# A change to a kernel

A Trainium2 kernel in Tile. Each change is traced through the code before it is run; then its result is given, and at the end why.

## The inputs

From the reference program:

~~~python
D_MODEL = 1024
BATCH = 1
SEQ = 256
DEPTH = 2
GRID_W = 64
CTX_LEN = 256
EPS = 1e-6
DIFF_HEADS = 6
DIFF_DH = 64
DIFF_QK = DIFF_HEADS * 2 * DIFF_DH
DIFF_V = DIFF_HEADS * 2 * DIFF_DH
FOURIER_GROUPS = 4
FOURIER_GC = 64
FOURIER_W = FOURIER_GROUPS * FOURIER_GC
EVEN_IN = 2 * DIFF_QK + DIFF_V + FOURIER_W
EVEN_MIX = DIFF_V + FOURIER_W
Q_BLOCK = 128
ROPE_BASE = 10000.0
ROPE_PAIRS = DIFF_DH // 4
CHUNK = 128
SGU_GROUPS = 8
SGU_GC = 128
SGU_W = SGU_GROUPS * SGU_GC
ODD_IN = 2 * SGU_W
PEER_HEADS = 8
N_KEYS = 128
N_EXPERTS = N_KEYS * N_KEYS
PEER_TOPK = 16
PEER_DQ = 256
PEER_HALF = PEER_DQ // 2
PEER_BLOCK = 128
N_EVEN = (DEPTH + 1) // 2
N_ODD = DEPTH // 2
kernel_name = 'hybrid_diffattn_fourier_sgu_peer_dit'
_drawn_inputs = setup_inputs
def setup_inputs(seed: int = 0) -> dict:
    key = jax.random.key(seed)
    ks = jax.random.split(key, 24)
    D = D_MODEL
    def nrm(k, shape, s):
        return jax.random.normal(k, shape, jnp.float32) * s
    return {
        'x': nrm(ks[0], (BATCH, SEQ, D), 1.0),
        'c': nrm(ks[1], (BATCH, D), 1.0),
        'ctx': nrm(ks[2], (BATCH, CTX_LEN, D), 1.0),
        'c_ctx': nrm(ks[3], (D,), 1.0),
        'ada_w': nrm(ks[4], (DEPTH, D, 6 * D), 0.5 * D ** -0.5),
        'ada_b': nrm(ks[5], (DEPTH, 6 * D), 0.02),
        'norm1_g': 1.0 + nrm(ks[6], (DEPTH, D), 0.02),
        'norm2_g': 1.0 + nrm(ks[7], (DEPTH, D), 0.02),
        'final_g': 1.0 + nrm(ks[8], (D,), 0.02),
        'even_w_in': nrm(ks[9], (N_EVEN, D, EVEN_IN), D ** -0.5),
        'even_w_out': nrm(ks[10], (N_EVEN, EVEN_MIX, D), EVEN_MIX ** -0.5),
        'diff_lambda': nrm(ks[11], (N_EVEN, 4, DIFF_DH), 0.1),
        'diff_norm_g': 1.0 + nrm(ks[12], (N_EVEN, 2 * DIFF_DH), 0.02),
        'odd_w_in': nrm(ks[13], (N_ODD, D, ODD_IN), D ** -0.5),
        'odd_b_in': nrm(ks[14], (N_ODD, ODD_IN), 0.02),
        'sgu_norm_g': 1.0 + nrm(ks[15], (N_ODD, SGU_W), 0.02),
        'sgu_w': nrm(ks[16], (N_ODD, SGU_GROUPS, CHUNK, CHUNK), 0.5 * CHUNK ** -0.5),
        'sgu_b': 1.0 + nrm(ks[17], (N_ODD, SGU_GROUPS, CHUNK), 0.02),
        'odd_w_out': nrm(ks[18], (N_ODD, SGU_W, D), SGU_W ** -0.5),
        'peer_wq': nrm(ks[19], (DEPTH, D, PEER_HEADS * PEER_DQ), D ** -0.5),
        'peer_keys': nrm(ks[20], (DEPTH, PEER_HEADS, 2, N_KEYS, PEER_HALF), PEER_HALF ** -0.5),
        'peer_u': nrm(ks[21], (DEPTH, N_EXPERTS, D), D ** -0.5),
        'peer_v': nrm(ks[22], (DEPTH, N_EXPERTS, D), 0.5),
    }
def setup_inputs(seed=0):
    import zlib
    import numpy as np
    out = dict(_drawn_inputs(seed))
    spreads = {}
    factors = {'norm1_g': 4.394,
     'norm2_g': 9.095,
     'final_g': 9.051,
     'diff_norm_g': 6.034,
     'odd_b_in': 7.672,
     'sgu_norm_g': 50.073,
     'sgu_b': 26.782}
    for name, (base, spread) in spreads.items():
        noise = np.random.default_rng([zlib.crc32(name.encode()), seed]).standard_normal(out[name].shape)
        drawn = base * np.exp(spread * noise) if base else spread * noise
        out[name] = jnp.asarray(drawn.astype(out[name].dtype))
    for name, factor in factors.items():
        out[name] = (out[name] * factor).astype(out[name].dtype)
    return out
~~~

## The kernel

This version passes the check below. Parts that the changes do not touch are left out, as marked.

~~~python
import math
from contextlib import ExitStack
import numpy as np
import concourse.bass as bass
import concourse.tile as tile
from concourse import mybir
from concourse._compat import with_exitstack
F32 = mybir.dt.float32
F32R = mybir.dt.float32r
F16 = mybir.dt.float16
I32 = mybir.dt.int32
U32 = mybir.dt.uint32
AF = mybir.ActivationFunctionType
OP = mybir.AluOpType
AX = mybir.AxisListType
PSUM = bass.MemoryType.PSUM
P = 128
D = 1024
KT = 8
T = 256
EPS = 1e-6
NEG = -3.0e38
LAM_INIT = 0.8 - 0.6 * math.exp(0.0)
C_NORM = 0
C_ADAB = C_NORM + 5 * 8
C_HEADG = C_ADAB + 2 * 48
C_BU = C_HEADG + 1
C_SGUG = C_BU + 8
C_END = C_SGUG + 8
K_PERM = 0
K_COS = K_PERM + 128
K_SIN = K_COS + 256
K_DFT = K_SIN + 256
K_CH = K_DFT + 1024
K_IOTA = K_CH + 256
K_END = K_IOTA + 128
K_ID = K_END
RAW_BUFS = 4
HL_BUFS = 3
AHEAD = 2
POOL_KT = 5
TB = 4
GSCALE = 16384.0
class Stream:
    def __init__(self, nc, raw_pool, hl_pool):
        self.nc = nc
        self.raw_pool, self.hl_pool = raw_pool, hl_pool
        self.specs = []
        self.raw = {}
        self.hl = {}
        self.loaded = 0
        self.freed = 0
        self.gone = set()
        self.next_split = 0
        self.pos = 0
        self.pool_kt = POOL_KT
    def add(self, src, n, kind):
        for i in range(n):
            self.specs.append((src[i], kind))
    def load(self):
        while self.loaded < len(self.specs) and self.loaded < self.freed + RAW_BUFS:
            t = self.raw_pool.tile([P, 1024], F32, name="raw")
            self.nc.sync.dma_start(t, self.specs[self.loaded][0])
            self.raw[self.loaded] = t
            self.loaded += 1
    def _free(self, n):
        self.gone.add(n)
        while self.freed in self.gone:
            self.gone.remove(self.freed)
            self.freed += 1
        self.load()
    def _split(self, n):
        nc = self.nc
        raw = self.raw.pop(n)
        hi = self.hl_pool.tile([P, KT, P], F32R, name="whi")
        lo = self.hl_pool.tile([P, KT, P], F32R, name="wlo")
        r = raw.rearrange("p (k c) -> p k c", k=KT)
        nc.scalar.activation(hi, r, AF.Copy)
        hf = hi.bitcast(F32)
        a = self.pool_kt
        nc.gpsimd.tensor_tensor(lo[:, :a], r[:, :a], hf[:, :a], op=OP.subtract)
        if a < KT:
            nc.vector.tensor_tensor(lo[:, a:], r[:, a:], hf[:, a:], op=OP.subtract)
        self.hl[n] = (hi, lo)
        self._free(n)
    def ahead(self):
        self.load()
        while self.next_split < len(self.specs) and len(self.hl) < AHEAD:
            n = self.next_split
            if n >= self.loaded:
                return
            self.next_split += 1
            if self.specs[n][1] == "split":
                self._split(n)
    def next(self):
        n = self.pos
        assert self.specs[n][1] == "split"
        if n not in self.hl:
            self.ahead()
        self.pos += 1
        return self.hl.pop(n)
    def next_raw(self):
        n = self.pos
        assert self.specs[n][1] == "raw"
        self.load()
        self.pos += 1
        return n, self.raw.pop(n)
@with_exitstack
def trunk(ctx, tc, a, out):
    nc = tc.nc
    ctx.enter_context(tc.manual_schedule())
    stat = ctx.enter_context(tc.tile_pool(name="stat", bufs=1))
    raws = ctx.enter_context(tc.tile_pool(name="raws", bufs=RAW_BUFS))
    hls = ctx.enter_context(tc.tile_pool(name="hls", bufs=HL_BUFS))
    ps = ctx.enter_context(tc.tile_pool(name="ps", bufs=2, space=PSUM))
    V, A_, G = nc.vector, nc.scalar, nc.gpsimd
    def mmb():
        return ps.tile([P, 512], F32, name="mm", bufs=2)
    def gb():
        return ps.tile([P, 512], F32, name="gg", bufs=2)
    def accb():
        return ps.tile([P, 512], F32, name="acc", bufs=4)
    S = Stream(nc, raws, hls)
    S.add(a["ada0h"], 16, "split")
    S.add(a["w_in_v"], 6, "split")
    for h in range(6):
        S.add(a["w_in_k"][h:h + 1], 1, "split")
        S.add(a["w_in_q"][h:h + 1], 1, "split")
    S.add(a["w_in_f"], 2, "split")
    S.add(a["w_out0"], 8, "split")
    def peer_specs(l):
        for i in range(2):
            S.add(a[f"wq{l}"][8 * i:8 * i + 8], 8, "split")
            S.add(a[f"keys{l}"][i:i + 1], 1, "raw")
        S.add(a[f"eu{l}"], 128, "split")
        for i in range(128):
            S.add(a[f"ev{l}"][i:i + 1], 1, "split")
    peer_specs(0)
    S.add(a["o_in_v"], 8, "split")
    S.add(a["o_in_u"], 8, "split")
    S.add(a["sgu_wT"], 1, "raw")
    S.add(a["w_out1"], 8, "split")
    peer_specs(1)
    cT = stat.tile([P, KT, 2], F32, name="cT")
    A_.dma_start(cT, a["cT"])
    cols = stat.tile([P, C_END], F32, name="cols")
    x = stat.tile([P, KT, T], F32, name="x")
    ident = stat.tile([P, P], F32, name="ident")
    ones = stat.tile([P, 1], F32, name="ones")
    rep = stat.tile([P, P, TB], F16, name="rep")
    V.memset(ones, 1.0)
    mhalf = stat.tile([P, 2], F32, name="mhalf")
    V.memset(mhalf, -0.5)
    S.load()
    mod = stat.tile([P, 2, 48], F32, name="mod")
    sc1 = stat.tile([P, 8], F32, name="sc1")
    thi = stat.tile([P, KT, T], F32R, name="thi")
    tlo = stat.tile([P, KT, T], F32R, name="tlo")
    def ncol(i, n=1):
        return cols[:, i:i + n]
    cs = stat.tile([P, KT, 2], F32, name="cs")
    A_.activation(cs, cT, AF.Silu)
    def mm3(o, whi, wlo, xhi, xlo, start, stop):
        nc.tensor.matmul(o, lhsT=whi, rhs=xhi, start=start, stop=False)
        nc.tensor.matmul(o, lhsT=whi, rhs=xlo, start=False, stop=False)
        nc.tensor.matmul(o, lhsT=wlo, rhs=xhi, start=False, stop=stop)
    def lin(o, unit, xhi, xlo, order=range(KT)):
        whi, wlo = unit
        for j, k in enumerate(order):
            mm3(o, whi[:, k, :], wlo[:, k, :], xhi[:, k, :], xlo[:, k, :], j == 0, j == KT - 1)
    def wide(outs, units, acts):
        parts = [get() for get in units]
        for i0 in range(0, len(outs), 2):
            for half, (whi, wlo) in enumerate(parts):
                for i in range(i0, i0 + 2):
                    o, (th, tl) = outs[i], acts[i]
                    for k in range(4):
                        kk = half * 4 + k
                        wh = whi[:, 2 * k:2 * k + 2, :].rearrange("p a c -> p (a c)")
                        wl = wlo[:, 2 * k:2 * k + 2, :].rearrange("p a c -> p (a c)")
                        nc.tensor.matmul(o, lhsT=th[:, kk, :], rhs=wh, start=kk == 0 and i % 2 == 0,
                                         stop=False, skip_group_check=True)
                        nc.tensor.matmul(o, lhsT=th[:, kk, :], rhs=wl, start=False, stop=False,
                                         skip_group_check=True)
                        nc.tensor.matmul(o, lhsT=tl[:, kk, :], rhs=wh, start=False,
                                         stop=kk == 7 and i % 2 == 1, skip_group_check=True)
    def sums(p, sq, first, last):
        for tt in range(2):
            nc.tensor.matmul(p[:, tt:tt + 1], lhsT=sq[:, tt * P:(tt + 1) * P], rhs=ones,
                             start=first and tt == 0, stop=last and tt == 1, skip_group_check=True)
    def inv_rms(pool, p, width):
        m = pool.tile([P, 4], F32, name="ir")
        V.tensor_scalar(m[:, 0:2], p[:, 0:2], 1.0 / width, EPS, op0=OP.mult, op1=OP.add)
        G.tensor_tensor(m[:, 2:4], m[:, 0:2], mhalf, op=OP.pow)
        return m[:, 2:4]
    def spread(r):
        p = gb()
        for tt in range(2):
            nc.tensor.matmul(p[:, tt * P:(tt + 1) * P], lhsT=r[:, tt:tt + 1].to_broadcast([P, P]), rhs=ident,
                             start=True, stop=True)
        return p[:, :T]
    class Norm:
        def __init__(self, pool, src, scale=None):
            self.pool, self.src, self.late, self.n, self.scale = pool, src, [], 0, scale
            self.p = gb()
            self.xs = pool.tile([P, KT, T], F32, name="xs", bufs=1) if scale is not None else None
        def feed(self, k, lag=0):
            sq = self.pool.tile([P, T], F32, name="sq", bufs=3)
            A_.activation(sq, self.src[:, k, :], AF.Square)
            if self.xs is not None:
                V.tensor_scalar(self.xs[:, k, :], self.src[:, k, :], self.scale[:, k:k + 1], None, op0=OP.mult)
            self.late.append(sq)
            self.drain(lag)
        def drain(self, lag=0):
            while len(self.late) > lag:
                sums(self.p, self.late.pop(0), self.n == 0, self.n == KT - 1)
                self.n += 1
        def rstd(self):
            self.drain()
            return spread(inv_rms(self.pool, self.p, D))
        def apply(self, shift, hi, lo):
            r = self.rstd()
            rs = self.pool.tile([P, T], F32, name="rq", bufs=1)
            A_.activation(rs, r, AF.Copy)
            for k in range(KT):
                t = self.pool.tile([P, T], F32, name="nt", bufs=4)
                if k in (2, 4, 6):
                    G.tensor_tensor(t, self.xs[:, k, :], rs, op=OP.mult)
                else:
                    V.tensor_tensor(t, self.xs[:, k, :], r, op=OP.mult)
                A_.activation(hi[:, k, :], t, AF.Identity, bias=shift[:, k:k + 1])
                V.scalar_tensor_tensor(lo[:, k, :], t, shift[:, k:k + 1], hi[:, k, :].bitcast(F32),
                                       op0=OP.add, op1=OP.subtract)
    class Ada:
        def __init__(self, pool, bufs, lag, src, layer, first, acc, copy=None):
            self.pool, self.bufs, self.lag = pool, bufs, lag
            self.src, self.layer, self.first, self.acc, self.copy = src, layer, first, acc, copy
            self.tiles, self.loaded, self.n, self.due, self.part = {}, 0, 0, [], None
            self.load(bufs)
        def load(self, upto):
            while self.loaded < min(upto, self.src.shape[0]):
                t = self.pool.tile([P, 512], F32, name="ada", bufs=self.bufs)
                nc.sync.dma_start(t, self.src[self.loaded])
                self.tiles[self.loaded] = t
                self.loaded += 1
        def step(self, n=1):
            for _ in range(n):
                if self.n >= self.src.shape[0]:
                    return
                chunk, k = divmod(self.n, KT)
                u = self.tiles.pop(self.n)
                if self.copy:
                    self.column()
                elif k == 4:
                    self.cols()
                if k == 0:
                    self.ac = self.acc()
                    V.tensor_scalar(self.ac, u, cs[:, k, 0:1], None, op0=OP.mult)
                else:
                    V.scalar_tensor_tensor(self.ac, u, cs[:, k, 0:1], self.ac, op0=OP.mult, op1=OP.add)
                if k == KT - 1:
                    self.due += [(self.first + 4 * chunk + c, self.ac[:, c * P:(c + 1) * P]) for c in range(4)]
                self.n += 1
                self.load(self.n + self.bufs - self.lag)
        def put(self, p, o, n):
            V.tensor_tensor(mod[:, self.layer, o:o + n], p[:, :n], ncol(C_ADAB + self.layer * 48 + o, n), op=OP.add)
        def column(self):
            if self.part:
                o, am = self.part
                p = gb()
                nc.tensor.matmul(p[:, 0:1], lhsT=am, rhs=ones, start=True, stop=True)
                self.put(p, o, 1)
                self.part = None
            if self.due:
                o, ac = self.due.pop(0)
                self.part = o, self.copy()
                A_.activation(self.part[1], ac, AF.Copy)
        def cols(self):
            while self.copy and (self.part or self.due):
                self.column()
            while self.due:
                p = gb()
                o = self.due[0][0]
                for c in range(4):
                    nc.tensor.matmul(p[:, c:c + 1], lhsT=self.due.pop(0)[1], rhs=ones, start=True, stop=True)
                self.put(p, o, 4)
    def mod_scale(o, sc, g):
        V.scalar_tensor_tensor(o, sc, 1.0, g, op0=OP.add, op1=OP.mult)
    def split_to(hi, lo, src):
        A_.activation(hi, src, AF.Copy)
        V.tensor_tensor(lo, src, hi.bitcast(F32), op=OP.subtract)
    def residual(nrm, d, p, gate):
        V.scalar_tensor_tensor(x[:, d, :], p, gate, x[:, d, :], op0=OP.mult, op1=OP.add)
        nrm.feed(d, lag=2)
    with ExitStack() as mx:
        hst = ExitStack()
        hp = hst.enter_context(tc.tile_pool(name="m0h", bufs=1, side="right"))
        chi = hp.tile([P, KT, T], F32R, name="chi")
        clo = hp.tile([P, KT, T], F32R, name="clo")
        big = mx.enter_context(tc.tile_pool(name="m0", bufs=1))
        cst = big.tile([P, K_END], F32, name="cst")
        vt = big.tile([P, 4, 768], F32, name="vt")
        ft = big.tile([P, 2, 256], F32, name="ft")
        mhi = big.tile([P, KT, T], F32R, name="mhi")
        mlo = big.tile([P, KT, T], F32R, name="mlo")
        lamb = big.tile([P, 256], F32, name="lamb")
        ob = big.tile([P, 6, T], F32, name="ob")
        hg = big.tile([P, 1], F32, name="hg")
        with tc.tile_pool(name="m0n", bufs=2) as npl:
            xc = npl.tile([P, KT, T], F32, name="xc", bufs=1)
            A_.dma_start(xc, a["ctxT"])
            A_.dma_start(cols, a["cols"])
            A_.dma_start(ident, a["consts"][:, K_ID:])
            csr = npl.tile([P, KT, 4], F32R, name="csr", bufs=1)
            A_.activation(csr[:, :, 0:2], cs, AF.Copy)
            V.tensor_tensor(csr[:, :, 2:4], cs, csr[:, :, 0:2].bitcast(F32), op=OP.subtract)
            xn = npl.tile([P, KT, T], F32, name="xn", bufs=1)
            A_.dma_start(xn, a["xT"])
            nc0, nx0 = Norm(npl, xc), Norm(npl, xn)
            pa = [accb() for _ in range(4)]
            S.pool_kt = 3
            for i in range(16):
                v, k = divmod(i, KT)
                unit = S.next()
                S.ahead()
                for c in range(2):
                    for j in range(2):
                        rhs = unit[j].rearrange("p a b -> p (a b)")[:, c * 512:c * 512 + 512]
                        nc.tensor.matmul(pa[2 * v + c][0:4, :], lhsT=csr[:, k, :], rhs=rhs,
                                         start=k == 0 and j == 0, stop=k == KT - 1 and j == 1)
                if i < 8:
                    nc0.feed(k)
                else:
                    if i == 8:
                        rc = nc0.rstd()
                    if i == 13:
                        A_.dma_start(cst, a["consts"][:, :K_END])
                        A_.dma_start(lamb, a["lam"].to_broadcast([P, 256]))
                        ada0 = Ada(big, 7, 3, a["ada0t"][:48], 0, 16,
                                   lambda: big.tile([P, 512], F32, name="acca", bufs=2))
                        A_.dma_start(x, a["xT"])
                    V.tensor_tensor(xc[:, k, :], xc[:, k, :], rc, op=OP.mult)
                    nx0.feed(k)
            S.pool_kt = POOL_KT
            rx = nx0.rstd()
            ar = npl.tile([4, 2048], F32, name="ar", bufs=1)
            pt = mmb()
            for i in range(4):
                if i % 2:
                    A_.activation(ar[:, i * 512:i * 512 + 512], pa[i][0:4, :], AF.Copy)
                else:
                    V.tensor_copy(ar[:, i * 512:i * 512 + 512], pa[i][0:4, :])
            for c in range(16):
                nc.tensor.transpose(pt[:, 4 * c:4 * c + 4], ar[:, c * P:(c + 1) * P], ident[0:4, 0:4])
            pv = pt[:, :64].rearrange("p (c m) -> p c m", m=4)
            modc = npl.tile([P, 2, 16], F32, name="modc", bufs=1)
            sc1c = npl.tile([P, 8], F32, name="sc1c", bufs=1)
            for j, dst, sc, src, hi, lo in ((1, modc[:, 0, :], sc1c, xc, chi, clo),
                                            (0, mod[:, 0, 0:16], sc1, xn, thi, tlo)):
                V.tensor_tensor(modc[:, 1, :], pv[:, :, j], ncol(C_ADAB, 16), op=OP.add)
                V.tensor_tensor(dst, pv[:, :, 2 + j], modc[:, 1, :], op=OP.add)
                mod_scale(sc, dst[:, 8:16], ncol(C_NORM, 8))
                if j == 0:
                    for k in range(KT):
                        V.tensor_tensor(xn[:, k, :], xn[:, k, :], rx, op=OP.mult)
                for k in range(KT):
                    h = npl.tile([P, T], F32, name="nh", bufs=3)
                    V.tensor_scalar(h, src[:, k, :], sc[:, k:k + 1], dst[:, k:k + 1], op0=OP.mult, op1=OP.add)
                    A_.activation(hi[:, k, :], h, AF.Copy)
                    (G if k % 2 else V).tensor_tensor(lo[:, k, :], h, hi[:, k, :].bitcast(F32), op=OP.subtract)
        tmp = mx.enter_context(tc.tile_pool(name="m0t", bufs=2))
        acts = ([(chi[:, :, i * P:(i + 1) * P], clo[:, :, i * P:(i + 1) * P]) for i in range(2)]
                + [(thi[:, :, i * P:(i + 1) * P], tlo[:, :, i * P:(i + 1) * P]) for i in range(2)])
        def unit():
            u = S.next()
            S.ahead()
            return u
        for c in range(3):
            banks = [accb() for _ in range(2)]
            ada0.step(3)
            wide([banks[i // 2][:, (i % 2) * 256:(i % 2) * 256 + 256] for i in range(4)], [unit, unit], acts)
            ada0.step(3)
            for i in range(4):
                A_.activation(vt[:, i, c * 256:(c + 1) * 256],
                              banks[i // 2][:, (i % 2) * 256:(i % 2) * 256 + 256], AF.Copy)
        V.tensor_copy(rep, cst[:, K_IOTA:K_IOTA + P][:, :, None].to_broadcast([P, P, TB]))
        lw = big.tile([P, 4], F32, name="lw")
        lt = big.tile([P, 64], F32, name="lt")
        for j in range(2):
            V.scalar_tensor_tensor(lt, lamb[:, 128 * j:128 * j + 64], 1.0,
                                   lamb[:, 128 * j + 64:128 * j + 128],
                                   op0=OP.mult, op1=OP.mult, accum_out=lw[:, j:j + 1])
        A_.activation(lw[:, 0:2], lw[:, 0:2], AF.Exp)
        V.tensor_tensor(lw[:, 2:3], lw[:, 0:1], lw[:, 1:2], op=OP.subtract)
        V.tensor_scalar(lw[:, 3:4], lw[:, 2:3], LAM_INIT, -1.0, op0=OP.add, op1=OP.mult)
        nlam = lw[:, 3:4]
        V.tensor_scalar(hg, ncol(C_HEADG), 1.0 - LAM_INIT, None, op0=OP.mult)
        def rope_a(src_ps):
            s = tmp.tile([P, T], F32, name="rs")
            A_.activation(s, src_ps, AF.Copy)
            return s
        def rope_b(s, dst):
            p = gb()
            nc.tensor.matmul(p[:, :T], lhsT=cst[:, K_PERM:K_PERM + P], rhs=s, start=True, stop=True)
            m = tmp.tile([P, T], F32, name="rm")
            V.tensor_tensor(m, p[:, :T], cst[:, K_SIN:K_SIN + T], op=OP.mult)
            c = tmp.tile([P, T], F32, name="rc")
            G.tensor_tensor(c, s, cst[:, K_COS:K_COS + T], op=OP.mult)
            V.tensor_tensor(dst, m, c, op=OP.add)
        qk, ea, av, hs, hr = {}, {}, {}, {}, {}
        def scores(h):
            qh, kh = qk.pop(h)
            pp = []
            z = tmp.tile([P, 20], F32, name="z")
            for i in range(4):
                m, qt = i // 2, i % 2
                p = accb()
                nc.tensor.matmul(p, lhsT=qh[m * 64:(m + 1) * 64, qt * P:(qt + 1) * P],
                                 rhs=kh[m * 64:(m + 1) * 64, :], start=True, stop=True)
                V.tensor_reduce(z[:, i:i + 1], p, axis=AX.X, op=OP.max)
                pp.append(p)
            V.tensor_scalar(z[:, 4:8], z[:, 0:4], -0.125, None, op0=OP.mult)
            E = []
            for i in range(4):
                e = tmp.tile([P, 512], F32, name="e", bufs=4)
                A_.activation(e, pp[i], AF.Exp, bias=z[:, 4 + i:5 + i], scale=0.125, accum_out=z[:, 8 + i:9 + i])
                E.append(e)
            ea[h] = (z, E)
        def blend(h):
            z, E = ea.pop(h)
            V.reciprocal(z[:, 12:16], z[:, 8:12])
            V.tensor_scalar(z[:, 16:18], z[:, 14:16], nlam, None, op0=OP.mult)
            ea[h] = []
            for qt in range(2):
                e2 = tmp.tile([P, 512], F32, name="e2", bufs=1)
                V.tensor_scalar(e2, E[2 + qt], z[:, 16 + qt:17 + qt], None, op0=OP.mult)
                aa = tmp.tile([P, 512], F32, name="aa", bufs=2)
                V.scalar_tensor_tensor(aa, E[qt], z[:, 12 + qt:13 + qt], e2, op0=OP.mult, op1=OP.add)
                ea[h].append(aa)
        def turn(h):
            aT = tmp.tile([P, 4, T], F32, name="aT", bufs=1)
            for qt, aa in enumerate(ea.pop(h)):
                p = accb()
                for k in range(4):
                    nc.tensor.transpose(p[:, k * P:(k + 1) * P], aa[:, k * P:(k + 1) * P], ident)
                A_.activation(aT[:, :, qt * P:(qt + 1) * P], p.rearrange("p (k q) -> p k q", k=4), AF.Copy)
            av[h] = aT
        def values(h):
            aT = av.pop(h)
            p = gb()
            for k in range(4):
                nc.tensor.matmul(p[:, :T], lhsT=vt[:, k, h * P:(h + 1) * P], rhs=aT[:, k, :],
                                 start=k == 0, stop=k == 3)
            sq = tmp.tile([P, T], F32, name="osq")
            A_.activation(sq, p[:, :T], AF.Square)
            A_.activation(ob[:, h, :], p[:, :T], AF.Copy)
            hs[h] = sq
        def head_sum(h):
            pn = gb()
            sums(pn, hs.pop(h), True, True)
            hr[h] = inv_rms(tmp, pn, P)
        def head_norm(h):
            r = spread(hr.pop(h))
            o2 = tmp.tile([P, T], F32, name="oo2")
            V.scalar_tensor_tensor(o2, ob[:, h, :], hg, r, op0=OP.mult, op1=OP.mult)
            split_to(mhi[:, h, :], mlo[:, h, :], o2)
        for h in range(6):
            kh = tmp.tile([P, 2 * T], F32, name="kh")
            qh = tmp.tile([P, T], F32, name="qh")
# ... lines 470 to 507 left out
        for ct in range(2):
# ... lines 509 to 513 left out
            f = tmp.tile([P, 512], F32, name="fx")
# ... lines 515 to 519 left out
        for ct in range(2):
# ... lines 521 to 524 left out
            y = tmp.tile([P, T], F32, name="fy")
# ... lines 526 to 541 left out
    def peer(layer):
        with ExitStack() as px:
            sm = px.enter_context(tc.tile_pool(name="sm", bufs=1))
            wsp = px.enter_context(tc.tile_pool(name="wsp", bufs=2))
            i1T = sm.tile([P, T], F16, name="i1T")
            i2T = sm.tile([P, T], F16, name="i2T")
            gT = [sm.tile([P, T], F16, name=f"gT{i}") for i in range(2)]
            A = [px.enter_context(tc.tile_pool(name="A0", bufs=1)).tile([P, 64, T], F32, name="A0"), None]
            rt = ExitStack()
            rp = rt.enter_context(tc.tile_pool(name="rp", bufs=1))
            sc = rp.tile([P, 2, 16, P], F32, name="sc")
            with tc.tile_pool(name="rq", bufs=2) as rq:
                rest = None
                if layer == 0:
                    rest = Ada(wsp, 2, 0, a["ada0t"][48:], 0, 40, lambda: rq.tile([P, 512], F32, name="acca"))
                for half in range(2):
                    qp = rq.tile([P, 8, T], F32, name="qp", bufs=1)
# ... lines 559 to 582 left out
            def routing():
                Vv_ = rp.tile([P, 2, 16, 16], F32, name="V")
                I = rp.tile([P, 2, 16, 16], U32, name="I")
                If = rp.tile([P, 2, 16, 16], F32, name="If")
                cand = rp.tile([P, 8, 112], F32, name="cand")
                CV = rp.tile([P, 2, 8, 16], F32, name="CV")
                CI = rp.tile([P, 8, 16], U32, name="CI")
                ab = [rp.tile([P, 8, 16], I32, name=f"ab{i}") for i in range(4)]
                af = [rp.tile([P, 8, 16], F32, name=f"af{i}") for i in range(4)]
                sel = rp.tile([P, 8, 16], F32, name="sel")
                i16 = rp.tile([P, 16], F32, name="i16")
                V.tensor_copy(i16, rep[:, :16, 0])
                oh = rp.tile([P, 4, 16, 16], F32, name="oh")
                pick = [rp.tile([P, 2, 8, 16], F32, name=f"pick{i}") for i in range(2)]
                gt = rp.tile([P, 2, 8, 16], F32, name="gt")
                gs = rp.tile([P, 2, 8], F32, name="gs")
                gi = rp.tile([P, 2, 8], F32, name="gi")
                yield
                for tt in range(2):
                    for l in range(16):
                        s = sc[:, tt, l, :]
                        v, i = Vv_[:, tt, l], I[:, tt, l]
                        s2 = rp.tile([P, P], F32, name="s2", bufs=2)
# ... lines 606 to 621 left out
                    for h in range(8):
                        s = cand[:, h, :]
                        s2 = rp.tile([P, P], F32, name="s2", bufs=2)
# ... lines 625 to 676 left out
            def gphase(hf):
                todo = []
                for b in range(T // 8):
                    for q in range(8 // TB):
                        t0 = b * 8 + q * TB
                        o2 = wsp.tile([P, P, TB], F16, name="o2", bufs=3)
                        o1 = wsp.tile([P, 64, TB], F16, name="o1", bufs=1)
                        og = [wsp.tile([P, 64, TB], F16, name=f"og{j}", bufs=3) for j in range(2)]
# ... lines 685 to 698 left out
            def mult_in(hf, b, todo):
                pg = gb()
                for q, (o2, og) in enumerate(todo):
                    for t in range(TB):
                        for j in range(2):
                            nc.tensor.matmul(pg[:, (q * TB + t) * 64:(q * TB + t + 1) * 64],
                                             lhsT=o2[:, :, t], rhs=og[j][:, :, t], start=j == 0, stop=j == 1)
                av = A[hf][:, :, b * 8:b * 8 + 8].rearrange("p i t -> p t i")
                V.scalar_tensor_tensor(av, pg.rearrange("p (t i) -> p t i", i=64), 1.0 / GSCALE, av,
                                       op0=OP.mult, op1=OP.mult)
            def run(gen, n):
                for _ in range(n):
                    if next(gen, "end") == "end":
                        return True
                return False
            def wsplit(i):
                split_to(thi[:, i % 4, :], tlo[:, i % 4, :], A[i // 64][:, i % 64, :])
# ... lines 716 to 718 left out
            for i in range(128):
                if i == 64:
# ... lines 721 to 724 left out
                    A[1] = px.enter_context(tc.tile_pool(name="A1", bufs=1)).tile([P, 64, T], F32, name="A1")
# ... lines 726 to 738 left out
            if layer == 0:
                ada1 = Ada(wsp, 2, 0, a["ada1t"], 1, 0, mmb, lambda: wsp.tile([P, P], F32, name="am", bufs=1))
# ... lines 741 to 765 left out
    with ExitStack() as mx:
        big = mx.enter_context(tc.tile_pool(name="m1", bufs=1))
        tmp = mx.enter_context(tc.tile_pool(name="m1t", bufs=2))
# ... lines 769 to 773 left out
        bvb = big.tile([P, 1024], F32, name="bvb")
        A_.dma_start(bvb, a["bv"].to_broadcast([P, 1024]))
        bsb = big.tile([P, 8, P], F32, name="bsb")
        A_.dma_start(bsb.rearrange("p g c -> p (g c)"), a["bs"].to_broadcast([P, 1024]))
        ut = big.tile([P, 8, T], F32, name="ut")
        vv = big.tile([P, 2, 1024], F32, name="vv")
        vn = big.tile([P, 2, 1024], F32, name="vn")
        st1 = big.tile([P, 16], F32, name="st1")
        for c in range(4):
            bank = accb()
            wide([bank[:, i * 256:i * 256 + 256] for i in range(2)], [unit, unit], acts[2:])
            for tt in range(2):
                z = tmp.tile([P, 256], F32, name="z")
# ... lines 787 to 799 left out
        mhi = big.tile([P, KT, T], F32R, name="m1hi")
        mlo = big.tile([P, KT, T], F32R, name="m1lo")
        for g in range(8):
# ... lines 803 to 806 left out
            s = tmp.tile([P, 2, P], F32, name="s")
# ... lines 808 to 810 left out
            mm = tmp.tile([P, T], F32, name="m")
# ... lines 812 to 823 left out
    with tc.tile_pool(name="fin", bufs=2) as fin:
# ... lines 825 to 828 left out
        o = fin.tile([P, KT, T], F32, name="fo", bufs=1)
# ... lines 830 to 834 left out
def _shape_constants():
    c = np.zeros((P, K_END + P), np.float32)
    c[:, K_ID:K_ID + P] = np.eye(P)
    perm = np.zeros((P, P))
    for m in range(2):
        for i in range(64):
            q, r = divmod(i, 16)
            s = m * 64 + (q ^ 1) * 16 + r
            perm[s, m * 64 + i] = -1.0 if q % 2 == 0 else 1.0
    c[:, K_PERM:K_PERM + P] = perm
    rows = T // 64
    rr = np.repeat(np.arange(rows, dtype=np.float32), 64)
    cc = np.tile(np.arange(64, dtype=np.float32), rows)
    inv = (np.float32(10000.0) ** (-np.arange(16, dtype=np.float32) / np.float32(16))).astype(np.float32)
    ar = (rr[:, None] * inv).astype(np.float32)
    ac = (cc[:, None] * inv).astype(np.float32)
    ang = np.concatenate([ar, ar, ac, ac], axis=-1).astype(np.float64)
    c[:, K_COS:K_COS + T] = np.tile(np.cos(ang).T, (2, 1))
    c[:, K_SIN:K_SIN + T] = np.tile(np.sin(ang).T, (2, 1))
    j = np.arange(T)
    th = 2 * np.pi * ((j[:, None] * j[None, :]) % T) / T
    cs = np.concatenate([np.cos(th), np.sin(th)], axis=1) / 128.0
    c[:, K_DFT:K_DFT + 512] = cs[:P]
    c[:, K_DFT + 512:K_DFT + 1024] = cs[P:]
    j = np.arange(64)
    th = 2 * np.pi * ((j[:, None] * j[None, :]) % 64) / 64
    for g in range(2):
        c[g * 64:(g + 1) * 64, K_CH + g * 64:K_CH + (g + 1) * 64] = np.cos(th)
        c[g * 64:(g + 1) * 64, K_CH + P + g * 64:K_CH + P + (g + 1) * 64] = -np.sin(th)
    c[:, K_IOTA:K_IOTA + P] = np.arange(P)
    return c
def _units(w):
    n = w.shape[1] // P
    return np.ascontiguousarray(w.reshape(KT, P, n, P).transpose(2, 1, 0, 3)).reshape(n, P, 1024)
def _wide(w):
    n = w.shape[1] // 256
    return np.ascontiguousarray(w.reshape(2, 4, P, n, 256).transpose(3, 0, 2, 1, 4)).reshape(2 * n, P, 1024)
def _long(w, c=1024):
    n = w.shape[1] // c
    return np.ascontiguousarray(w.reshape(KT, P, n, c).transpose(2, 0, 1, 3)).reshape(KT * n, P, c)
def _cols(v):
    return np.asarray(v).reshape(-1, P).T
def _layout(i):
    f = {k: np.asarray(v) for k, v in i.items()}
    a = {}
    a["xT"] = _cols_tokens(f["x"][0])
    a["ctxT"] = _cols_tokens(f["ctx"][0])
    a["cT"] = np.ascontiguousarray(np.stack([_cols(f["c"][0]), _cols(f["c_ctx"])], axis=-1))
    a["cols"] = np.ascontiguousarray(np.concatenate(
        [_cols(f["norm1_g"][0]), _cols(f["norm1_g"][1]), _cols(f["norm2_g"][0]), _cols(f["norm2_g"][1]),
         _cols(f["final_g"]), _cols(f["ada_b"][0]), _cols(f["ada_b"][1]), _cols(f["diff_norm_g"][0]),
         _cols(f["odd_b_in"][0, :1024]), _cols(f["sgu_norm_g"][0])], axis=1))
    a["consts"] = _shape_constants()
    a["lam"] = np.ascontiguousarray(f["diff_lambda"].reshape(1, 256))
    a["ada0h"] = _long(f["ada_w"][0][:, :2048])
    a["ada0t"] = _long(f["ada_w"][0][:, 2048:], 512)
    a["ada1t"] = _long(f["ada_w"][1], 512)
    w = f["even_w_in"][0]
    a["w_in_q"] = _units(w[:, :768])
    a["w_in_k"] = _units(w[:, 768:1536])
    a["w_in_v"] = _wide(w[:, 1536:2304])
    a["w_in_f"] = _wide(w[:, 2304:])
    a["w_out0"] = _units(f["even_w_out"][0])
    a["o_in_u"] = _units(f["odd_w_in"][0][:, :1024])
    a["o_in_v"] = _wide(f["odd_w_in"][0][:, 1024:])
    a["bv"] = np.ascontiguousarray(f["odd_b_in"][:, 1024:])
    a["bs"] = np.ascontiguousarray(f["sgu_b"].reshape(1, 1024))
    a["sgu_wT"] = np.ascontiguousarray(f["sgu_w"][0].transpose(2, 0, 1)).reshape(1, P, 1024)
    a["w_out1"] = _units(f["odd_w_out"][0])
    for l in range(2):
        a[f"wq{l}"] = _units(f["peer_wq"][l])
        k = f["peer_keys"][l].reshape(2, 8, P, P)
        a[f"keys{l}"] = np.ascontiguousarray(k.transpose(0, 3, 1, 2)).reshape(2, P, 1024)
        e = f["peer_u"][l].reshape(P, P, KT, P)
        a[f"eu{l}"] = np.ascontiguousarray(e.transpose(0, 3, 2, 1)).reshape(P, P, 1024)
        a[f"ev{l}"] = np.ascontiguousarray(f["peer_v"][l]).reshape(P, P, 1024)
    return a
def _cols_tokens(t):
    return np.ascontiguousarray(t.reshape(T, KT, P).transpose(2, 1, 0))
def kernel(**inputs):
    import concourse.bacc as bacc
    from concourse.bass_utils import run_bass_kernel_spmd
    arrays = _layout(inputs)
    nc = bacc.Bacc("TRN2", target_bir_lowering=False, num_devices=1)
    aps = {}
    for n, v in arrays.items():
        aps[n] = nc.dram_tensor(f"in_{n}", v.shape, mybir.dt.from_np(v.dtype), kind="ExternalInput").ap()
    out = nc.dram_tensor("out_0_dram", (P, KT, T), F32, kind="ExternalOutput").ap()
# ... lines 923 to 925 left out
    o = np.asarray(r.results[0]["out_0_dram"])
    return np.ascontiguousarray(o.transpose(2, 1, 0)).reshape(1, T, D)
~~~

## The check

Each version is built for the chip and then run in the instruction-level simulator with its race detector on. The run must end, and the outputs must be finite and agree with the reference within bounds. A version can fail by a data race, a semaphore race, a deadlock, NaN or inf, wrong values, a read of memory that it has not written, or a refusal by the build. The simulator fills memory that was never written with NaN and refuses most reads of bytes that still belong to an earlier tile. Tile gives a tile its slot at its first write; tiles of one tag take their slots in the order in which the code first writes them, while other ready work may be reordered; a deadlock over slots is found when the kernel is built.

## Change 1, to the kernel above

~~~diff
--- before.py
+++ after.py
@@ -37,7 +37,6 @@
 K_ID = K_END
 RAW_BUFS = 4
 HL_BUFS = 3
-AHEAD = 2
 POOL_KT = 5
 TB = 4
 GSCALE = 16384.0
@@ -54,6 +53,7 @@
         self.next_split = 0
         self.pos = 0
         self.pool_kt = POOL_KT
+        self.held = 1
     def add(self, src, n, kind):
         for i in range(n):
             self.specs.append((src[i], kind))
@@ -85,7 +85,7 @@
         self._free(n)
     def ahead(self):
         self.load()
-        while self.next_split < len(self.specs) and len(self.hl) < AHEAD:
+        while self.next_split < len(self.specs) and len(self.hl) < HL_BUFS - self.held:
             n = self.next_split
             if n >= self.loaded:
                 return
@@ -121,8 +121,12 @@
     def accb():
         return ps.tile([P, 512], F32, name="acc", bufs=4)
     S = Stream(nc, raws, hls)
-    S.add(a["ada0h"], 16, "split")
-    S.add(a["w_in_v"], 6, "split")
+    S.add(a["ada0h"], 8, "raw")
+    S.add(a["w_in_v"], 1, "split")
+    S.add(a["ada0h"][8:], 4, "raw")
+    S.add(a["w_in_v"][1:], 1, "split")
+    S.add(a["ada0h"][12:], 4, "raw")
+    S.add(a["w_in_v"][2:], 4, "split")
     for h in range(6):
         S.add(a["w_in_k"][h:h + 1], 1, "split")
         S.add(a["w_in_q"][h:h + 1], 1, "split")
@@ -168,22 +172,20 @@
         whi, wlo = unit
         for j, k in enumerate(order):
             mm3(o, whi[:, k, :], wlo[:, k, :], xhi[:, k, :], xlo[:, k, :], j == 0, j == KT - 1)
+    def wide_part(o, part, act, kk, start, stop):
+        (whi, wlo), (th, tl), k = part, act, kk % 4
+        wh = whi[:, 2 * k:2 * k + 2, :].rearrange("p a c -> p (a c)")
+        wl = wlo[:, 2 * k:2 * k + 2, :].rearrange("p a c -> p (a c)")
+        nc.tensor.matmul(o, lhsT=th[:, kk, :], rhs=wh, start=start, stop=False, skip_group_check=True)
+        nc.tensor.matmul(o, lhsT=th[:, kk, :], rhs=wl, start=False, stop=False, skip_group_check=True)
+        nc.tensor.matmul(o, lhsT=tl[:, kk, :], rhs=wh, start=False, stop=stop, skip_group_check=True)
     def wide(outs, units, acts):
         parts = [get() for get in units]
         for i0 in range(0, len(outs), 2):
-            for half, (whi, wlo) in enumerate(parts):
+            for kk in range(KT):
                 for i in range(i0, i0 + 2):
-                    o, (th, tl) = outs[i], acts[i]
-                    for k in range(4):
-                        kk = half * 4 + k
-                        wh = whi[:, 2 * k:2 * k + 2, :].rearrange("p a c -> p (a c)")
-                        wl = wlo[:, 2 * k:2 * k + 2, :].rearrange("p a c -> p (a c)")
-                        nc.tensor.matmul(o, lhsT=th[:, kk, :], rhs=wh, start=kk == 0 and i % 2 == 0,
-                                         stop=False, skip_group_check=True)
-                        nc.tensor.matmul(o, lhsT=th[:, kk, :], rhs=wl, start=False, stop=False,
-                                         skip_group_check=True)
-                        nc.tensor.matmul(o, lhsT=tl[:, kk, :], rhs=wh, start=False,
-                                         stop=kk == 7 and i % 2 == 1, skip_group_check=True)
+                    wide_part(outs[i], parts[kk // 4], acts[i], kk, kk == 0 and i % 2 == 0,
+                              kk == KT - 1 and i % 2 == 1)
     def sums(p, sq, first, last):
         for tt in range(2):
             nc.tensor.matmul(p[:, tt:tt + 1], lhsT=sq[:, tt * P:(tt + 1) * P], rhs=ones,
@@ -308,81 +310,92 @@
         hg = big.tile([P, 1], F32, name="hg")
         with tc.tile_pool(name="m0n", bufs=2) as npl:
             xc = npl.tile([P, KT, T], F32, name="xc", bufs=1)
+            A_.dma_start(cols, a["cols"])
             A_.dma_start(xc, a["ctxT"])
-            A_.dma_start(cols, a["cols"])
+            A_.dma_start(x, a["xT"])
             A_.dma_start(ident, a["consts"][:, K_ID:])
-            csr = npl.tile([P, KT, 4], F32R, name="csr", bufs=1)
-            A_.activation(csr[:, :, 0:2], cs, AF.Copy)
-            V.tensor_tensor(csr[:, :, 2:4], cs, csr[:, :, 0:2].bitcast(F32), op=OP.subtract)
-            xn = npl.tile([P, KT, T], F32, name="xn", bufs=1)
-            A_.dma_start(xn, a["xT"])
-            nc0, nx0 = Norm(npl, xc), Norm(npl, xn)
-            pa = [accb() for _ in range(4)]
-            S.pool_kt = 3
-            for i in range(16):
-                v, k = divmod(i, KT)
-                unit = S.next()
+            sh = npl.tile([P, KT, 2], F32, name="sh", bufs=1)
+            sc = npl.tile([P, KT, 2], F32, name="sc", bufs=1)
+            b1 = npl.tile([P, KT], F32, name="b1", bufs=1)
+            V.tensor_scalar(b1, ncol(C_ADAB + 8, 8), 1.0, None, op0=OP.add)
+            def modulation(d):
+                p = mmb()
+                for j in range(2):
+                    n, u = S.next_raw()
+                    u = u.rearrange("p (k c) -> p k c", k=KT)
+                    for k in range(KT):
+                        nc.tensor.matmul(p[:, 2 * j:2 * j + 2], lhsT=u[:, k, :], rhs=cs[:, k, :],
+                                         start=k == 0, stop=k == KT - 1)
+                    S._free(n)
+                    S.ahead()
+                V.tensor_scalar(sh[:, d, :], p[:, 0:2], ncol(C_ADAB + d), None, op0=OP.add)
+                V.tensor_scalar(sc[:, d, :], p[:, 2:4], b1[:, d:d + 1], ncol(C_NORM + d), op0=OP.add, op1=OP.mult)
+            def square_sums(src):
+                sq = npl.tile([P, KT, T], F32, name="sq", bufs=1)
+                A_.activation(sq, src, AF.Square)
+                for n in (4, 2, 1):
+                    V.tensor_tensor(sq[:, :n, :], sq[:, :n, :], sq[:, n:2 * n, :], op=OP.add)
+                p = gb()
+                sums(p, sq[:, 0, :], True, True)
+                return inv_rms(npl, p, D)
+            def rstd(r):
+                t = npl.tile([P, T], F32, name="rstd")
+                A_.activation(t, spread(r), AF.Copy)
+                return t
+            def modulate(d):
+                for e, j, src, r, hi, lo in ((G, 1, xc, rc, chi, clo), (V, 0, x, rx, thi, tlo)):
+                    t = npl.tile([P, T], F32, name="t", bufs=4)
+                    e.tensor_tensor(t, src[:, d, :], r, op=OP.mult)
+                    h = npl.tile([P, T], F32, name="h", bufs=4)
+                    V.tensor_scalar(h, t, sc[:, d, j:j + 1], sh[:, d, j:j + 1], op0=OP.mult, op1=OP.add)
+                    A_.activation(hi[:, d, :], t, AF.Identity, bias=sh[:, d, j:j + 1], scale=sc[:, d, j:j + 1])
+                    V.tensor_tensor(lo[:, d, :], h, hi[:, d, :].bitcast(F32), op=OP.subtract)
+            acts = ([(chi[:, :, i * P:(i + 1) * P], clo[:, :, i * P:(i + 1) * P]) for i in range(2)]
+                    + [(thi[:, :, i * P:(i + 1) * P], tlo[:, :, i * P:(i + 1) * P]) for i in range(2)])
+            def unit():
+                u = S.next()
                 S.ahead()
-                for c in range(2):
-                    for j in range(2):
-                        rhs = unit[j].rearrange("p a b -> p (a b)")[:, c * 512:c * 512 + 512]
-                        nc.tensor.matmul(pa[2 * v + c][0:4, :], lhsT=csr[:, k, :], rhs=rhs,
-                                         start=k == 0 and j == 0, stop=k == KT - 1 and j == 1)
-                if i < 8:
-                    nc0.feed(k)
-                else:
-                    if i == 8:
-                        rc = nc0.rstd()
-                    if i == 13:
-                        A_.dma_start(cst, a["consts"][:, :K_END])
-                        A_.dma_start(lamb, a["lam"].to_broadcast([P, 256]))
-                        ada0 = Ada(big, 7, 3, a["ada0t"][:48], 0, 16,
-                                   lambda: big.tile([P, 512], F32, name="acca", bufs=2))
-                        A_.dma_start(x, a["xT"])
-                    V.tensor_tensor(xc[:, k, :], xc[:, k, :], rc, op=OP.mult)
-                    nx0.feed(k)
-            S.pool_kt = POOL_KT
-            rx = nx0.rstd()
-            ar = npl.tile([4, 2048], F32, name="ar", bufs=1)
-            pt = mmb()
-            for i in range(4):
-                if i % 2:
-                    A_.activation(ar[:, i * 512:i * 512 + 512], pa[i][0:4, :], AF.Copy)
-                else:
-                    V.tensor_copy(ar[:, i * 512:i * 512 + 512], pa[i][0:4, :])
-            for c in range(16):
-                nc.tensor.transpose(pt[:, 4 * c:4 * c + 4], ar[:, c * P:(c + 1) * P], ident[0:4, 0:4])
-            pv = pt[:, :64].rearrange("p (c m) -> p c m", m=4)
-            modc = npl.tile([P, 2, 16], F32, name="modc", bufs=1)
-            sc1c = npl.tile([P, 8], F32, name="sc1c", bufs=1)
-            for j, dst, sc, src, hi, lo in ((1, modc[:, 0, :], sc1c, xc, chi, clo),
-                                            (0, mod[:, 0, 0:16], sc1, xn, thi, tlo)):
-                V.tensor_tensor(modc[:, 1, :], pv[:, :, j], ncol(C_ADAB, 16), op=OP.add)
-                V.tensor_tensor(dst, pv[:, :, 2 + j], modc[:, 1, :], op=OP.add)
-                mod_scale(sc, dst[:, 8:16], ncol(C_NORM, 8))
-                if j == 0:
-                    for k in range(KT):
-                        V.tensor_tensor(xn[:, k, :], xn[:, k, :], rx, op=OP.mult)
-                for k in range(KT):
-                    h = npl.tile([P, T], F32, name="nh", bufs=3)
-                    V.tensor_scalar(h, src[:, k, :], sc[:, k:k + 1], dst[:, k:k + 1], op0=OP.mult, op1=OP.add)
-                    A_.activation(hi[:, k, :], h, AF.Copy)
-                    (G if k % 2 else V).tensor_tensor(lo[:, k, :], h, hi[:, k, :].bitcast(F32), op=OP.subtract)
+                return u
+            def banked(banks):
+                return [banks[i // 2][:, (i % 2) * 256:(i % 2) * 256 + 256] for i in range(len(acts))]
+            def values_out(c, outs):
+                for i in range(4):
+                    A_.activation(vt[:, i, c * 256:(c + 1) * 256], outs[i], AF.Copy)
+            outs = banked([accb() for _ in range(2)])
+            parts = []
+            for d in range(3):
+                modulation(d)
+            rc = square_sums(xc)
+            rx = square_sums(x)
+            modulation(3)
+            rc, rx = rstd(rc), rstd(rx)
+            for d in range(3):
+                modulate(d)
+            parts.append(unit())
+            for d in range(KT):
+                if d < 4:
+                    modulation(d + 4)
+                if d == 1:
+                    S.held = 2
+                    parts.append(unit())
+                if d + 3 < KT:
+                    modulate(d + 3)
+                if d == 2:
+                    A_.dma_start(cst, a["consts"][:, :K_END])
+                    A_.dma_start(lamb, a["lam"].to_broadcast([P, 256]))
+                    ada0 = Ada(big, 7, 3, a["ada0t"][:48], 0, 16,
+                               lambda: big.tile([P, 512], F32, name="acca", bufs=2))
+                for i in range(4):
+                    wide_part(outs[i], parts[d // 4], acts[i], d, d == 0 and i % 2 == 0, d == KT - 1 and i % 2 == 1)
+            S.held = 1
+            values_out(0, outs)
         tmp = mx.enter_context(tc.tile_pool(name="m0t", bufs=2))
-        acts = ([(chi[:, :, i * P:(i + 1) * P], clo[:, :, i * P:(i + 1) * P]) for i in range(2)]
-                + [(thi[:, :, i * P:(i + 1) * P], tlo[:, :, i * P:(i + 1) * P]) for i in range(2)])
-        def unit():
-            u = S.next()
-            S.ahead()
-            return u
-        for c in range(3):
-            banks = [accb() for _ in range(2)]
-            ada0.step(3)
-            wide([banks[i // 2][:, (i % 2) * 256:(i % 2) * 256 + 256] for i in range(4)], [unit, unit], acts)
-            ada0.step(3)
-            for i in range(4):
-                A_.activation(vt[:, i, c * 256:(c + 1) * 256],
-                              banks[i // 2][:, (i % 2) * 256:(i % 2) * 256 + 256], AF.Copy)
+        for c in range(1, 3):
+            outs = banked([accb() for _ in range(2)])
+            ada0.step(5)
+            wide(outs, [unit, unit], acts)
+            ada0.step(4)
+            values_out(c, outs)
         V.tensor_copy(rep, cst[:, K_IOTA:K_IOTA + P][:, :, None].to_broadcast([P, P, TB]))
         lw = big.tile([P, 4], F32, name="lw")
         lt = big.tile([P, 64], F32, name="lt")
@@ -886,7 +899,8 @@
          _cols(f["odd_b_in"][0, :1024]), _cols(f["sgu_norm_g"][0])], axis=1))
     a["consts"] = _shape_constants()
     a["lam"] = np.ascontiguousarray(f["diff_lambda"].reshape(1, 256))
-    a["ada0h"] = _long(f["ada_w"][0][:, :2048])
+    n = _units(f["ada_w"][0][:, :2048])
+    a["ada0h"] = np.ascontiguousarray(n.reshape(2, KT, P, 1024).transpose(1, 0, 2, 3)).reshape(16, P, 1024)
     a["ada0t"] = _long(f["ada_w"][0][:, 2048:], 512)
     a["ada1t"] = _long(f["ada_w"][1], 512)
     w = f["even_w_in"][0]
~~~

### Trace

1. The hunks, in order.
- `AHEAD` is removed and `self.held = 1` added. The `ahead()` bound becomes `HL_BUFS - self.held`, which touches tags `whi`/`wlo` (3 slots each).
- Stream specs: `ada0h` becomes "raw", interleaved with `w_in_v`. This touches tag `raw` (4 slots).
- `wide_part` is factored out, and `wide` now loops kk outside i. It touches the `acc` banks.
- The m0n block is rewritten. New tiles are `sh`, `sc`, `b1`, `sq`, `rstd`, `t`, `h`. PSUM uses `mm` (modulation), `gg` (sums, spread) and two `acc` banks. `x` is loaded early. The writes to `mod[:, 0, 0:16]` and `sc1` go away.
- The c loop runs 1..2 with 5+4 `ada0` steps. `acts` and `unit` move.
- `_layout`: `ada0h` is reordered.

2. Layout. `_units` gives 16 units [p, k, c], with unit n covering columns 128n..128n+127. The reshape (2, 8) and transpose put shift unit d at index 2d and scale unit d+8 at 2d+1. `lhsT=u[:, k, :]` with `rhs=cs[:, k, :]` gives [128 features, 2]. Column 0 is c, used with x (j=0), and column 1 is c_ctx, used with xc (j=1). Shift takes `ncol(C_ADAB + d)`. Scale is (p + ada_b[8+d] + 1)·`ncol(C_NORM + d)`, the old `mod_scale` value.

3. Spec order against use. Positions: 0-7 raw, 8 split, 9-12 raw, 13 split, 14-17 raw, 18-51 split. `add(src, n)` takes `src[0..n-1]`, so the slices give ada 8-11, v1, ada 12-15, v2-5. Consumption: modulation 0-3 takes 0-7, `unit()` takes 8, modulation 4 and 5 take 9-12, the d==1 `unit()` takes 13, modulation 6 and 7 take 14-17. Every assert on kind holds.

4. Does a `raw` slot get reloaded while it is still needed? `S.load()` gives loaded=4.
- n=0: freed=1, load 4. `ahead` walks `next_split` over raw specs 0-4.
- n=4: freed=5, load 8, and `ahead` splits 8. `gone`={8}, hl={8}.
- n=5, 6: loads 9, 10. n=7: freed jumps to 9, loads 11, 12.
- n=9: freed=10, load 13, split at once, hl={13}.
- n=10, 11: loads 14, 15. n=12: freed=14, loads 16, 17.
- n=14: load 18. n=17: freed=18, loaded=22.

Each load comes after `_free(n)`, which follows the eight matmuls reading unit n, so at most four raw tiles are live.

5. Can `whi`/`wlo` exceed three live tiles? Split 8 is first and split 13 second. At d==1, `S.held = 2` is set before `unit()`, so the bound is 1. `next()` pops 13, and `ahead` passes 14-17 and stops at loaded=18. At d=2, n=14, spec 18 is split, the third tile, and hl length 1 stops the loop. `parts[0]` is read until d=3 and `parts[1]` until d=7. Tiles 8, 13 and 18 fill exactly three slots.

6. After `S.held = 1`, c=1. `unit()` pops 18 and splits 19 and 20 into the slots of 8 and 13, whose readers are already traced. The second `unit()` pops 19 and splits 21, with 18, 19, 20 live. Is that a slot deadlock? The old code did the same with `AHEAD = 2`: at c=0 it split 16 to 19 before any matmul, so that count needs resolving by queue. Split 21 waits for tile 18, released by the `wide` matmuls on PE. Those matmuls need tiles 18 and 19, `acts`, and fresh `acc` banks, all produced earlier in the ACT, Pool and DVE queues. Work queued behind split 21 is `ada0.step(4)` and `values_out`, and PE does not wait on these for c=1. At c=2, `cols()` matmuls need DVE `ac` writes that precede split 22. No cycle forms.

7. PSUM in `modulation`. Group j=0 writes columns 0:2, and group j=1 starts on 2:4 in the same `mm` bank. The Trainium skill, PSUM — Partial Sum Buffer, says a first matmul clears the written bits of the bank, not the data, and that matmuls complete in program order. Group 0 has stopped by then, so columns 0:2 stay readable. Both DVE reads follow the last matmul, and Tile serialises the two engines on one bank. `mm` rotates over 2 slots, each released by those reads.

8. PSUM in the new `wide_part` loop. Each `acc` bank holds two groups. At d=0, i=0 starts bank 0 and writes 0:256. i=1 has `start=False`, finds bits clear on 256:512 and overwrites, which is the single-start idiom of that page. i=2 and i=3 repeat it in bank 1. At d=4 `parts[1]` is read with k=0, and d=7 uses k=3 and stops at i=1, 3. Modulation groups in between use other banks. `wide` with kk outside i keeps one start per bank.

9. Who writes before each read? `modulate(d+3)` needs modulation d+3: 3 comes before the loop, and d+4 is issued one trip ahead (modulate 7 at d=4, modulation 7 at d=3). `wide_part` at d reads `chi/thi[:, d]`, written three trips earlier. `cols` is loaded before `b1`. `cst` and `lamb` load at d==2, ahead of `rep`.

10. Norm and engines. `square_sums` folds 8→4→2→1 in place into `sq[:, 0, :]`, with disjoint second inputs, and `sums` reduces over partitions. `sq` with bufs=1 is reused after the PE read. `ir` and `rstd` have two tiles each in 2 slots. `G.tensor_tensor(t, xc, rc)` reads only SBUF, because `rstd` copies `spread` out of PSUM. The activation uses fp32 SBUF pointer scale and bias, which the Trainium skill, ScalarE: Activation LUTs, allows. `lo = h - hi` makes hi+lo equal h even if ACT's single rounding differs from DVE's. The pool loses `xn` and `ar` (16 KiB) and gains about 15 KiB net through `sq`, `t`, `h`, `rstd`, less `nh`, so space does not grow.

11. Removed writes and step counts. `mod[:, 0, 0:16]` and `sc1` are no longer written here. No printed line reads them afterwards, and `ada0` fills from column 16. Their later uses and the remaining `ada0.step` calls lie in left-out lines. The steps total 18 before and after (3·6, 2·9). `ada` with 7 slots loads to n+4 after each step, within the 7 slots.

12. Weighing. No printed line gives a fault that is certain. The remaining risks are a group check on the two-group `mm` bank without `skip_group_check`, and unseen reads of `mod[:, 0, 0:16]`. The riskiest new access is the third `whi`/`wlo` split while both `parts` are live. `S.held = 2` before `parts.append(unit())` closes it. The version is expected to pass.

Verdict before the run: it passes the check (chance of passing: 77 in 100).

### Result

The version passed the check.

## Why change 1 passed

A near version read memory that it had not written, or went out of bounds:

~~~text
RuntimeError: Attempt to read data for sbuf tensor mod_87 (id: 17) accessed memory that's partially uninitialized
~~~

From that version to this one:

~~~diff
--- before.py
+++ after.py
@@ -393,7 +393,7 @@
         for c in range(1, 3):
             outs = banked([accb() for _ in range(2)])
-            ada0.step(3)
+            ada0.step(5)
             wide(outs, [unit, unit], acts)
-            ada0.step(3)
+            ada0.step(4)
             values_out(c, outs)
         V.tensor_copy(rep, cst[:, K_IOTA:K_IOTA + P][:, :, None].to_broadcast([P, P, TB]))
~~~

The fragile place is the `ada0.step` count. `Ada` walks `a["ada0t"][:48]`, 8 steps per chunk and 6 chunks. It fills `mod[:, 0, 16:40]` only through `put`, called by `cols()` after a chunk's `k == KT - 1` step. The rule comes from the code: a column of `mod` is written only once enough steps have been traced before its reader.

The old `for c in range(3)` made 3·(3+3) = 18 steps. The change moves c=0 into the `m0n` block without steps and loops `range(1, 3)`. `ada0.step(5)` and `ada0.step(4)` give 2·9 = 18, so the later code finds `ada0` at the same n as in the passing kernel.

The near version kept `ada0.step(3)` twice, giving 2·6 = 12, six short. After 12 steps (n = 0 to 11), `cols()` has put nothing, because chunk 0 goes out at n=12. After 18 steps, columns 16 to 19 are written. With `ada0` six steps short, a read of `mod` met unwritten columns: "mod_87 ... partially uninitialized".

The message names neither reader nor columns. The later steps and reads are in left-out lines, and the reader is likely a gate, shift or scale slice in columns 16 to 39. The chip was not run.

The trace in hindsight. Step 11 decided it: "18 before and after (3·6, 2·9)" is correct. Step 12 ranked the third `whi`/`wlo` split as the riskiest access instead.

False steps:
- Step 4, "n=17: freed=18, loaded=22": spec 18 was split at n=14 and sat in `gone`, so freed=19 and loaded=23.
- Step 5, "`ahead` passes 14-17": the calls after n=10, 11 and 12 had already moved `next_split` to 18, so it returns at once.
- Step 6, "at c=0 it split 16 to 19 before any matmul": the old code split 16 and 17 in the `ada0h` loop, at i=14 and i=15. At c=0 it split only 18 and 19, before the matmuls of `wide`.
- Step 10, "gains about 15 KiB net": this leaves out the three 1 KiB `sq` slots of the old `Norm`. The net gain is about 12 KiB per partition (8+4+4+2 less 3+3), so space still does not grow.

Step 11 rested on left-out lines for `mod[:, 0, 0:16]`, `sc1` and the later steps. The pass shows no read of unwritten bytes there in the simulator, and no group fault on the two-group `mm` bank.

To carry over. When a loop that also drives a background stepper such as `ada0.step` loses a trip, recount the total steps before and after. Then check that the columns it fills are still written before their first read.
